# A change to a kernel

A Trainium2 kernel in raw Bass. Each change is traced through the code before it is run; then its result is given, and at the end why.

## The inputs

From the reference program:

~~~python
D_MODEL = 1024
BATCH = 1
SEQ = 1024
DEPTH = 1
CHUNK = 64
Q_BLOCK = 128
HEAD_DIM = 64
A_HEADS = 4
A_VDIM = 2 * HEAD_DIM
B_HEADS = 8
B_LEFT_CHUNKS = 8
B_BAND = (B_LEFT_CHUNKS + 1) * CHUNK
B_REL_CLIP = 128
C_HEADS = 8
T5_BUCKETS = 32
T5_MAX_DIST = 2048
N_BRANCH = 3
A_QK_W = A_HEADS * 2 * HEAD_DIM
A_V_W = A_HEADS * A_VDIM
B_W = B_HEADS * HEAD_DIM
C_W = C_HEADS * HEAD_DIM
IN_WIDTH = 2 * A_QK_W + A_V_W + 3 * B_W + 3 * C_W + C_HEADS + N_BRANCH * D_MODEL
D_FF = -(-8 * D_MODEL // (3 * 256)) * 256
RMS_EPS = 1e-6
NEG_INF = -1e30
kernel_name = "hybrid_gated_diff_band_forget_block"
_drawn_inputs = setup_inputs
def setup_inputs(seed: int = 0) -> dict:
    key = jax.random.key(seed)
    ks = jax.random.split(key, 20)
    f32 = jnp.float32
    nrm = lambda k, shape, s: jax.random.normal(k, shape, f32) * s
    return {
        "x": nrm(ks[0], (BATCH, SEQ, D_MODEL), 1.0),
        "norm_mix_g": 1.0 + nrm(ks[1], (DEPTH, D_MODEL), 0.05),
        "w_in": nrm(ks[2], (DEPTH, D_MODEL, IN_WIDTH), D_MODEL ** -0.5),
        "b_forget": jax.random.uniform(ks[3], (DEPTH, C_HEADS), f32, 2.0, 6.0),
        "diff_lambda": nrm(ks[4], (DEPTH, 4, HEAD_DIM), 0.1),
        "diff_subln_g": 1.0 + nrm(ks[5], (DEPTH, A_VDIM), 0.05),
        "t5_table": nrm(ks[6], (T5_BUCKETS, A_HEADS), 0.5),
        "b_rel_table": nrm(ks[7], (DEPTH, B_REL_CLIP + CHUNK, B_HEADS), 0.5),
        "w_br_a": nrm(ks[8], (DEPTH, A_V_W, D_MODEL), A_V_W ** -0.5),
        "w_br_b": nrm(ks[9], (DEPTH, B_W, D_MODEL), B_W ** -0.5),
        "w_br_c": nrm(ks[10], (DEPTH, C_W, D_MODEL), C_W ** -0.5),
        "w_out": nrm(ks[11], (DEPTH, D_MODEL, D_MODEL), D_MODEL ** -0.5),
        "norm_ffn_g": 1.0 + nrm(ks[12], (DEPTH, D_MODEL), 0.05),
        "w_gate_up": nrm(ks[13], (DEPTH, D_MODEL, 2 * D_FF), D_MODEL ** -0.5),
        "w_down": nrm(ks[14], (DEPTH, D_FF, D_MODEL), D_FF ** -0.5),
        "final_norm_g": 1.0 + nrm(ks[15], (D_MODEL,), 0.05),
    }
def setup_inputs(seed=0):
    import zlib
    import numpy as np
    out = dict(_drawn_inputs(seed))
    spreads = {}
    factors = {'diff_lambda': 50.801}
    for name, (base, spread) in spreads.items():
        noise = np.random.default_rng([zlib.crc32(name.encode()), seed]).standard_normal(out[name].shape)
        drawn = base * np.exp(spread * noise) if base else spread * noise
        out[name] = __import__('jax').numpy.asarray(drawn.astype(out[name].dtype))
    for name, factor in factors.items():
        out[name] = (out[name] * factor).astype(out[name].dtype)
    return out
~~~

## The kernel

This version passes the check below. Parts that the changes do not touch are left out, as marked.

~~~python
import math
from contextlib import ExitStack
import numpy as np
import concourse.bass as bass
from concourse import mybir
F32 = mybir.dt.float32
F32R = mybir.dt.float32r
ALU = mybir.AluOpType
ACT = mybir.ActivationFunctionType
AX = mybir.AxisListType
P = 128
D = 1024
T = 1024
KT = D // P
TT = T // P
HALF = 512
# ... lines 17 to 21 left out
BR_K = BR_W // P
# ... lines 23 to 46 left out
KH = KT // 2
PRODUCTS = JOINS = 7
# ... lines 49 to 51 left out
T_PARTS, T_STEPS = 2, 22
# ... lines 53 to 100 left out
def build(nc, x, norm_mix_g, w_in, b_forget, diff_lambda, diff_subln_g, t5_table, b_rel_table,
# ... lines 102 to 119 left out
    with ExitStack() as whole:
        sb = lambda name, shape, dt=F32: whole.enter_context(nc.sbuf_tensor(name, shape, dt))
        keep = dict(
# ... lines 123 to 125 left out
            gain_ffn=sb("gain_ffn", [P, KT]),
            h_hi=sb("h_hi", [P, KT, T], F32R), h_lo=sb("h_lo", [P, KT, T], F32R),
            bias=sb("bias", [P, 2, 2, T]),
# ... lines 129 to 138 left out
        keep |= {n: whole.enter_context(nc.semaphore(n)) for n in (
            "gate_raw", "up_raw", "w_summed", "w_high", "w_low", "product", "first_out", "joined", "t_sums", "t_high", "t_low")}
        ps = whole.enter_context(nc.psum_tensor("ps", [P, 8 * HALF], F32))
# ... lines 142 to 144 left out
        with ExitStack() as late:
            merged = late.enter_context(nc.sbuf_tensor("merged", [P, KT * T], F32))
            keep["act_hi"] = late.enter_context(nc.sbuf_tensor("act_hi", [P, BR_K, T], F32R))
            keep["act_lo"] = late.enter_context(nc.sbuf_tensor("act_lo", [P, BR_K, T], F32R))
            block_merge(nc, ps, keep, scratch, merged, x_tiles, w_in_k, (w_br_a, w_br_b, w_br_c), w_out)
            block_ffn(nc, ps, keep, scratch, merged, x_tiles, w_out, w_gate_up, w_down, final_norm_g, out)
# ... lines 151 to 156 left out
def block_norm(nc, ps, keep, scratch, x_tiles, norm_mix_g, w_in_k, b_forget, diff_lambda, diff_subln_g,
               t5_table, b_rel_table, norm_ffn_g, t5_onehot, rel_onehot):
    h_hi, h_lo = keep["h_hi"], keep["h_lo"]
    with ExitStack() as ctx:
        sb = lambda name, shape, dt=F32: ctx.enter_context(nc.sbuf_tensor(name, shape, dt))
        sem = lambda name: ctx.enter_context(nc.semaphore(name))
# ... lines 163 to 207 left out
        tables[0] = tuple(x[:, :] for x in tables[0])
        def turn_bank(g):
            return bank(ps, 2 + g % 4)
# ... lines 211 to 218 left out
        def _(sp):
# ... lines 220 to 233 left out
            with nc.allow_non_contiguous_dma(reason="a few hundred short runs, once"):
                sp.dma_start(keep["gain_ffn"][:, :], norm_ffn_g[0].rearrange("(k p) -> p k", p=P)).then_inc(late_loaded, 16)
# ... lines 236 to 275 left out
        def _(act):
# ... lines 277 to 288 left out
            def scale(t):
                act.wait_ge(rstd_done, 1 if t < 3 else 3)
                nc.scalar.activation(x_all[:, t, :], x_all[:, t, :], ACT.Copy, scale=rstd[:, t:t + 1]).then_inc(scaled_act, 1)
            def h_high(g):
                half, k = divmod(g, KT)
                act.wait_ge(turned, g + 1)
                nc.scalar.activation(h_hi[:, k, half * HALF:(half + 1) * HALF], turn_bank(g), ACT.Copy,
                                     scale=keep["gain_mix"][:, k:k + 1]).then_inc(h_hi_done, 1)
# ... lines 297 to 314 left out
            scale(2)
# ... lines 316 to 334 left out
            scale(7)
# ... lines 336 to 351 left out
        def _(dve):
# ... lines 353 to 357 left out
            def square(t):
                dve.wait_ge(x_loaded[t], 16)
                nc.vector.tensor_tensor_reduce(out=junk[:, 2 + t % 4 // 2, :], in0=x_all[:, t, :], in1=x_all[:, t, :], scale=1.0, scalar=0.0,
# ... lines 361 to 372 left out
            def h_low(g):
# ... lines 374 to 376 left out
                nc.vector.scalar_tensor_tensor(out=h_lo[part], in0=turn_bank(g), scalar=keep["gain_mix"][:, k:k + 1],
# ... lines 378 to 400 left out
            for j in range(2):
                nc.vector.tensor_tensor_reduce(
                    out=lam_prod[:, j, :], in0=lam_in[:, 2 * j * HD:(2 * j + 1) * HD],
                    in1=lam_in[:, (2 * j + 1) * HD:(2 * j + 2) * HD], scale=1.0, scalar=0.0,
# ... lines 405 to 428 left out
        def _(pe):
# ... lines 430 to 441 left out
            def turn_block(g, j):
                half, k = divmod(g, KT)
                return nc.tensor.transpose(turn_bank(g)[:, j * P:(j + 1) * P],
# ... lines 445 to 520 left out
def block_attention(nc, ps, keep, scratch, w_in_k, w_br_b):
    h_hi, h_lo, ident = keep["h_hi"], keep["h_lo"], keep["ident_r"][:, :].bitcast(F32)
    with ExitStack() as ctx:
        sb = lambda name, shape, dt=F32: ctx.enter_context(nc.sbuf_tensor(name, shape, dt))
        sem = lambda name: ctx.enter_context(nc.semaphore(name))
# ... lines 526 to 529 left out
        bias = keep["bias"]
# ... lines 531 to 567 left out
        turn_bank = [bank(ps, 4), bank(ps, 5)]
# ... lines 569 to 579 left out
        def turned_place(pt, b, i, m, tile, size):
            at = tiles_of(b, i)[0] + tile - keys_of(b, 2 * (i // 2))[0]
            return pt[:, m, at:at + size, (i % 2) * P:(i % 2 + 1) * P]
# ... lines 583 to 683 left out
        def _(act):
# ... lines 685 to 687 left out
            def project_out(unit, g, par):
# ... lines 689 to 697 left out
                else:
                    nc.scalar.activation(q_st[0:HD, par, 0, cols], src[0:HD, :], ACT.Copy, scale=HD ** -0.5).then_inc(proj_hi, 1)
                    nc.scalar.activation(q_st[HD:P, par, 1, cols], src[HD:P, :], ACT.Copy, scale=HD ** -0.5).then_inc(proj_hi, 1)
            def v_hi(b, c, lc, par):
                act.wait_ge(turned, c["banks"] + (lc + 1))
                if b == 0:
                    dst = v_st[:, par, 4 * lc:4 * lc + 4, 0:P]
                    src = turn_bank[lc % 2].rearrange("p (t f) -> p t f", t=4)
                else:
                    dst = v_st[:, par, 4 * lc:4 * lc + 4, :].rearrange("p t (m x f) -> p t m x f", m=2, x=2)[:, :, :, 0, :]
                    src = turn_bank[lc % 2].rearrange("p (t m f) -> p t m f", t=4, m=2)
                nc.scalar.activation(dst, src, ACT.Copy).then_inc(turned_hi, 1)
            def exp(b, c, s):
# ... lines 711 to 716 left out
                nc.scalar.activation(row, row, ACT.Exp, scale=-1.0,
                                     bias=(shift if b == 2 else neg_max)[:, s % 4:s % 4 + 1],
                                     accum_out=rowsum[:, s % 4:s % 4 + 1]).then_inc(probs_ready, 1)
            def scale_probs(b, c, s):
                row = probs_of(b, s)[:, 0:tiles_of(b, place_of(b, s)[0])[1] * P]
                act.wait_ge(rinv_ready, UPB * UNIT_OUTS + STEPS * (c["unit"] - UPB) + (s + 1))
                nc.scalar.activation(row, row, ACT.Copy, scale=rinv[:, s % 4:s % 4 + 1]).then_inc(scaled[0], 1)
            def chunks_hi(b, c, s):
                done, tile = chunks_through(b, s - 1), 0
                i, m = place_of(b, s)
                for j, size in enumerate(chunks_of(b, i)):
                    lc = done + j
                    act.wait_ge(turned, c["banks"] + (V_CHUNKS + lc + 1))
                    if b == 0:
                        if lc >= 4:
                            act.wait_ge(pv_chunk, c["chunks"] + (lc - 3))
                        nc.scalar.activation(pta_hi[:, lc % 4, 0:size * P], turn_bank[lc % 2][:, 0:size * P], ACT.Copy).then_inc(turned_hi, 1)
                    else:
                        nc.scalar.activation(turned_place(ptb_hi, b, i, m, tile, size),
                                             turn_bank[lc % 2][:, 0:size * P].rearrange("p (t q) -> p t q", q=P),
                                             ACT.Copy).then_inc(turned_hi, 1)
                    tile += size
            def o_low_a(c, i):
                act.wait_ge(pv_chunk, c["chunks"] + chunks_through(0, 2 * i + 1))
                act.wait_ge(rinv_ready, c["outs"] + (i + 1))
                nc.scalar.activation(o_low[:, i % 2 * P:(i % 2 + 1) * P], pv_bank[:, P:2 * P], ACT.Copy,
                                     scale=rinv[:, 2 * (i % 4):2 * (i % 4) + 1]).then_inc(o_low_ready, 1)
# ... lines 744 to 803 left out
        def _(dve):
# ... lines 805 to 822 left out
            def v_low(b, c, lc, par):
                dve.wait_ge(turned_hi, c["banks"] + (lc + 1))
                if b == 0:
                    hi, lo = (v_st[:, par, 4 * lc:4 * lc + 4, x * P:(x + 1) * P] for x in range(2))
                    src = turn_bank[lc % 2].rearrange("p (t f) -> p t f", t=4)
                else:
                    both = v_st[:, par, 4 * lc:4 * lc + 4, :].rearrange("p t (m x f) -> p t m x f", m=2, x=2)
                    hi, lo = (both[:, :, :, x, :] for x in range(2))
                    src = turn_bank[lc % 2].rearrange("p (t m f) -> p t m f", t=4, m=2)
                nc.vector.tensor_tensor(lo, src, hi.bitcast(F32), ALU.subtract).then_inc(turned_out, 1)
            def read_scores(b, c, s):
# ... lines 834 to 844 left out
                nc.vector.tensor_tensor_reduce(out=row_view(probs_of(b, s)[:, 0:n * P], n), in0=scores_view(s, n),
                                               in1=row_view(window, n), scale=-1.0,
# ... lines 847 to 853 left out
            def chunks_low(b, c, s):
                done, tile = chunks_through(b, s - 1), 0
                i, m = place_of(b, s)
                for j, size in enumerate(chunks_of(b, i)):
                    lc = done + j
                    dve.wait_ge(turned_hi, c["banks"] + (V_CHUNKS + lc + 1))
                    if b == 0:
                        nc.vector.tensor_tensor(pta_lo[:, lc % 4, 0:size * P], turn_bank[lc % 2][:, 0:size * P],
                                                pta_hi[:, lc % 4, 0:size * P].bitcast(F32), ALU.subtract).then_inc(turned_out, 1)
                    else:
                        nc.vector.tensor_tensor(turned_place(ptb_lo, b, i, m, tile, size),
                                                turn_bank[lc % 2][:, 0:size * P].rearrange("p (t q) -> p t q", q=P),
# ... lines 866 to 954 left out
        def _(pe):
# ... lines 956 to 992 left out
            def turn_v(c):
                pe.wait_ge(proj_out, 6 * c["unit"] + 6)
                for lc in range(V_CHUNKS):
                    for j in range(4):
                        last = nc.tensor.transpose(turn_bank[lc % 2][:, j * P:(j + 1) * P],
                                                   v_fm[:, (4 * lc + j) * P:(4 * lc + j + 1) * P], ident[:, :])
                    last.then_inc(turned, 1)
            def turn_probs(b, c, s):
# ... lines 1001 to 1009 left out
                for j, size in enumerate(chunks_of(b, i)):
                    lc = done + j
                    pe.wait_ge(turned_out, c["banks"] + (V_CHUNKS + lc - 1))
                    for x in range(size):
                        last = nc.tensor.transpose(turn_bank[lc % 2][:, x * P:(x + 1) * P],
# ... lines 1015 to 1088 left out
def block_merge(nc, ps, keep, scratch, merged, x_tiles, w_in_k, w_br, w_out):
    h_hi, h_lo, ident = keep["h_hi"], keep["h_lo"], keep["ident_r"][:, :].bitcast(F32)
    with ExitStack() as ctx:
        sb = lambda name, shape, dt=F32: ctx.enter_context(nc.sbuf_tensor(name, shape, dt))
        sem = lambda name: ctx.enter_context(nc.semaphore(name))
# ... lines 1094 to 1099 left out
        also = lambda name, shape, dt, begins: nc.alloc_sbuf_tensor_at(name, shape, dt, offset=begins)
        t_half = also("gate_t_half", [P, 6, KH, HALF], F32R, 112640)
        t_whole = also("gate_t_sum", [P, 6, KH, HALF], F32, 112640)
        h_lo_sum = also("gate_h_lo_sum", [P, KT, T], F32, 34816)
        h_hi_room = also("gate_h_hi_room", [P, KH, T], F32, 2048)
        extra = also("gate_w_more", [P, 8, HALF], F32R, 161792)
        res = keep["residual"] = also("residual", [P, TT, D], F32, 178176)
        a_in = h_lo_sum[:, 0:KH, :].rearrange("p k t -> p (k t)").rearrange("p (t f) -> p t f", t=TT)
        sq = h_hi_room[:, 0, :].rearrange("p (n f) -> p n f", n=2)
        o_tile = h_hi_room[:, 1, :].rearrange("p (n f) -> p n f", n=2)
        o_hi = [o_first_hi, keep["act_hi"], h_hi[:, KH:KT, :]]
        o_lo = [o_first_lo, keep["act_lo"], h_lo[:, KH:KT, :]]
# ... lines 1112 to 1132 left out
        gate_raw, up_raw, summed, high, low, product, first_out, joined, t_sums, t_high, t_low = (keep[n] for n in (
            "gate_raw", "up_raw", "w_summed", "w_high", "w_low", "product", "first_out", "joined", "t_sums", "t_high", "t_low"))
# ... lines 1135 to 1150 left out
        def raw(f, n):
            a, b = loaded_a[f % 2], loaded_b[f % 2]
            if n in (SUM_1, SUM_2, SUM_3):
                at = (SUM_1, SUM_2, SUM_3).index(n)
                return keep["bias"][:, 0, at // 2, at % 2 * HALF:(at % 2 + 1) * HALF]
            return {A_1: a[:, 0:HALF], A_2: a[:, HALF:D], SUM_4: b[:, 0:HALF], B_2: b[:, HALF:D]}[n]
        first_sum, up_sum, gate_sum, last_sum = (keep["bias"][:, 1, n // 2, n % 2 * HALF:(n % 2 + 1) * HALF] for n in range(4))
        in_slots = lambda w: [flat2(w[:, 0, 0:KH, :]), flat2(w[:, 0, KH:KT, :]), flat2(w[:, 1, KH:KT, :])]
# ... lines 1159 to 1161 left out
        h_block = lambda kb, half: tuple(a[:, KH * kb:KH * (kb + 1), half * HALF:(half + 1) * HALF] for a in (h_hi, h_lo))
        h11, h12, h21, h22 = (h_block(kb, half) for kb in range(2) for half in range(2))
        t1, t2, t3 = ((t_half[:, 2 * n, :, :], t_half[:, 2 * n + 1, :, :]) for n in range(3))
        t1_sum, t2_sum, t3_sum = (t_whole[:, 2 * n + 1, :, :] for n in range(3))
        t4, t4_sum = h12, h_lo_sum[:, 0:KH, HALF:T]
        ACTIVATIONS = (h11, t1, t2, t3, h21, t4, h22)
        T1_AT, T2_AT, T3_AT, T4_AT = (3, 6), (8, 10), (13, 16), (19, T_STEPS)
# ... lines 1169 to 1298 left out
        def _(act):
# ... lines 1300 to 1307 left out
            def row_high(t):
                act.wait_ge(turned, t + 1)
                nc.scalar.activation(o_hi[2][:, :, t * P:(t + 1) * P], turn_view(t), ACT.Copy,
                                     scale=keep["gain_sub"][:, :]).then_inc(o_hi_done, 1)
# ... lines 1312 to 1323 left out
            def t_hi(block, whole, at, parts=range(T_PARTS)):
                for part in parts:
                    k = slice(KH // T_PARTS * part, KH // T_PARTS * (part + 1))
                    act.wait_ge(t_sums, at[part])
                    nc.scalar.activation(block[0][:, k, :], whole[:, k, :], ACT.Copy).then_inc(t_high, 1)
# ... lines 1329 to 1363 left out
            t_hi(t1, t1_sum, T1_AT)
# ... lines 1365 to 1367 left out
            t_hi(t2, t2_sum, T2_AT)
# ... lines 1369 to 1374 left out
            t_hi(t3, t3_sum, T3_AT)
# ... lines 1376 to 1380 left out
            t_hi(t4, t4_sum, T4_AT, [0])
# ... lines 1382 to 1384 left out
            t_hi(t4, t4_sum, T4_AT, [1])
# ... lines 1386 to 1402 left out
            for q in range(TILES):
# ... lines 1404 to 1417 left out
                if SPLIT_FIRST_AT <= q < SPLIT_FIRST_AT + 2:
# ... lines 1419 to 1421 left out
                    nc.scalar.activation(keep["act_hi"][:, 2 + k, :], merged[:, k * T:(k + 1) * T], ACT.Copy).then_inc(m_high, 1)
# ... lines 1423 to 1425 left out
        def _(dve):
# ... lines 1427 to 1444 left out
            def combine(parts, part, base, whole):
                k = slice(KH // T_PARTS * part, KH // T_PARTS * (part + 1))
                dst = whole[:, k, :]
                for n in range(len(parts) - 1):
                    sign, x = parts[n + 1]
                    if n:
                        dve.wait_ge(t_sums, base + n)
                    nc.vector.tensor_tensor(dst, as_f32(parts[0][1][:, k, :]) if n == 0 else dst, as_f32(x[:, k, :]),
                                            ALU.add if sign else ALU.subtract).then_inc(t_sums, 1)
            def t_lo(block, whole, number, part):
                k = slice(KH // T_PARTS * part, KH // T_PARTS * (part + 1))
                dve.wait_ge(t_high, T_PARTS * number + part + 1)
                nc.vector.tensor_tensor(block[1][:, k, :], whole[:, k, :], block[0][:, k, :].bitcast(F32),
                                        ALU.subtract).then_inc(t_low, 1)
            def w_low(f, n):
                dve.wait_ge(high, PRODUCTS * f + n + 1)
                nc.vector.tensor_tensor(c_lo[n], raw(f, n), c_hi[n].bitcast(F32), ALU.subtract).then_inc(low, 1)
# ... lines 1462 to 1472 left out
            sum_t1 = lambda part: combine([(1, h12[0]), (0, h11[0]), (1, h12[1]), (0, h11[1])], part, 3 * part, t1_sum)
            sum_t2 = lambda part: combine([(1, h22[0]), (0, t1_sum), (1, h22[1])], part, T1_AT[1] + 2 * part, t2_sum)
            sum_t3 = lambda part: combine([(1, h22[0]), (0, h12[0]), (1, h22[1]), (0, h12[1])], part, T2_AT[1] + 3 * part, t3_sum)
            sum_t4 = lambda part: combine([(1, h21[0]), (0, t2[0]), (1, h21[1]), (0, t2[1])], part, T3_AT[1] + 3 * part, t4_sum)
# ... lines 1477 to 1481 left out
            sum_t1(0)
            sum_t1(1)
            gate_low(3)
            dve.wait_ge(t_sums, T1_AT[1])
            sum_t2(0)
            sum_t2(1)
            gate_low(4)
            sum_t3(0)
            sum_t3(1)
            gate_low(5)
            for part in range(T_PARTS):
                t_lo(t1, t1_sum, 0, part)
            for part in range(T_PARTS):
                t_lo(t2, t2_sum, 1, part)
            for part in range(T_PARTS):
                t_lo(t3, t3_sum, 2, part)
            dve.wait_ge(gate_ready, ready_count(PLAIN_GATES, 1))
            dve.wait_ge(t_low, 3 * T_PARTS)
            sum_t4(0)
            w_low(0, A_1)
            w_low(0, SUM_1)
            sum_t4(1)
            w_low(0, SUM_2)
            t_lo(t4, t4_sum, 3, 0)
            w_low(0, SUM_3)
            t_lo(t4, t4_sum, 3, 1)
            for n in range(A_2, PRODUCTS):
                w_low(0, n)
            dve.wait_ge(o_lo_done, TT)
            for f in range(GATE_PAIRS):
                prepare = (lambda *which: [w_low(f + 1, n) for n in which]) if f + 1 < GATE_PAIRS else (lambda *which: None)
# ... lines 1513 to 1527 left out
            for q in range(TILES):
# ... lines 1529 to 1535 left out
                for half in range(2):
                    cols = slice(half * HALF, (half + 1) * HALF)
                    dst = merged[:, nt * T + half * HALF:nt * T + (half + 1) * HALF]
# ... lines 1539 to 1567 left out
                if SPLIT_FIRST_AT <= q < SPLIT_FIRST_AT + 4:
                    k, which = divmod(q - SPLIT_FIRST_AT, 2)
                    if which == 0:
                        dve.wait_ge(m_high, k + 1)
                        nc.vector.tensor_tensor(keep["act_lo"][:, 2 + k, :], merged[:, k * T:(k + 1) * T],
# ... lines 1573 to 1578 left out
        def _(pe):
# ... lines 1580 to 1588 left out
            def pair(f):
                for p in range(PRODUCTS):
# ... lines 1591 to 1611 left out
                    if p in (SUM_1, SUM_2, SUM_3):
                        pe.wait_ge(t_low, T_PARTS * p)
                    if p == B_2:
                        pe.wait_ge(t_low, 4 * T_PARTS)
                    wh, wl = (c[p].rearrange("p (k n) -> p k n", k=KH) for c in (c_hi, c_lo))
                    xh, xl = ACTIVATIONS[p]
                    for k in range(KH):
                        last = three_passes(nc, bank(ps, BANK_OF[p]), wh[:, k, :], wl[:, k, :], xh[:, k, :], xl[:, k, :],
                                            k == 0, k == KH - 1)
# ... lines 1621 to 1667 left out
def block_ffn(nc, ps, keep, scratch, merged, x_tiles, w_out, w_gate_up, w_down, final_norm_g, out):
# ... lines 1669 to 1674 left out
    with ExitStack() as ctx:
        sb = lambda name, shape, dt=F32: ctx.enter_context(nc.sbuf_tensor(name, shape, dt))
        sem = lambda name: ctx.enter_context(nc.semaphore(name))
# ... lines 1678 to 1683 left out
        also = lambda name, shape, dt, begins: nc.alloc_sbuf_tensor_at(name, shape, dt, offset=begins)
        h_lo_sum = also("h_lo_sum", [P, KT, T], F32, 34816)
        bias_half = also("bias_half", [P, 4 * HALF], F32R, 67584)
        gate_half = also("gate_first_half", [P, 2 * HALF], F32R, 83968)
        merged_half = also("merged_half", [P, KT * T], F32R, 112640)
        act_lo_sum = also("act_lo_sum", [P, BR_K, T], F32, 161792)
        stage = also("hidden_stage", [P, 2, T], F32, 145408)
        KB = FT // 2
        half_block = lambda name, begins: also(name, [P, KB, HALF], F32, begins)
        a_block = [half_block("down_a_even", 200704), half_block("down_a_odd", 2048)]
        b_block = [half_block("down_b_even", 178176), half_block("down_b_odd", 24576)]
        first_product = also("down_first", [P, 4, HALF], F32, 47104)
        gain = also("last_gain", [P, D], F32, 55296)
        last_junk = also("last_square", [P, 2, D], F32, 59392)
        ring_w = also("down_ring_w", [P, RING, 2, HALF], F32R, 79872)
        ring_a = also("down_ring_a", [P, RING, 2, HALF], F32R, 112640)
        down_rows = also("down_rows", [P, 2, D], F32, 178176)
# ... lines 1701 to 1706 stand in the diff
        normed = merged[:, 0:4 * D].rearrange("p (t d) -> p t d", t=4)
        junk = merged[:, 4 * D:6 * D].rearrange("p (t d) -> p t d", t=2)
        res_loaded = keep["x_loaded"]
        gain_loaded = sem("gain_loaded")
        res_stored, hidden_stored = sem("res_stored"), [sem("hidden_stored0"), sem("hidden_stored1")]
        half_squared, half_gained = sem("half_squared"), sem("half_gained")
        half_scaled, half_begun = sem("half_scaled"), sem("half_mean_begun")
# ... lines 1714 to 1717 left out
        squared, mean_done, root_done, scaled, turned, h2_hi, h2_lo = (sem("res_" + n) for n in
            ("squared", "mean_done", "root_done", "scaled", "turned", "h_hi", "h_lo"))
        chain = sem("res_chain")
        gate_ready, up_ready, silu_done, hid_done = (sem(n) for n in
            ("ffn_gate_ready", "ffn_up_ready", "silu_done", "hid_done"))
        final_done, out_stored = sem("final_done"), sem("out_stored")
        rstd_done = sem("last_rstd")
        block_loaded = [res_loaded[0:2], res_loaded[2:4]]
        back_loaded, rows_loaded = res_loaded[4:6]
        LOADED_FROM = 32
        (total_loaded, weight_sums_stored), WHOLE_FROM = w_loaded, 16 * (OUT_GROUPS + 2)
# ... lines 1729 to 1735 stand in the diff
        gate_raw, up_raw, summed, high, low, product, first_out, joined, t_sums, t_high, t_low = (keep[n] for n in (
            "gate_raw", "up_raw", "w_summed", "w_high", "w_low", "product", "first_out", "joined", "t_sums", "t_high", "t_low"))
        P_11, P_S1, P_S3, P_S2, P_12, P_22, P_S4 = range(PRODUCTS)
        S3_AT, S1_AT, S2_AT, S4_AT = range(4)
        T1_AT_ROW, T3_AT_ROW, T2_AT_ROW, T4_AT_ROW = range(4)
        STEPS_OUT = PRODUCTS * KB
# ... lines 1742 to 1756 left out
        def turn_bank(g):
            return bank(ps, 4 * (g // KT) + g % 4)
        def out_slab(n):
            return (h_hi[:, n - 2, :], h_lo[:, n - 2, :]) if n in (2, 3) else (act_hi[:, n % 4, :], act_lo[:, n % 4, :])
        GATE_A, SUM_1, SUM_2, SUM_3, GATE_B, UP_B, SUM_4 = range(PRODUCTS)
# ... lines 1762 to 1766 left out
        raw = {GATE_A: w_raw[:, 0, 0:HALF], GATE_B: w_raw[:, 0, HALF:D], "up_a": w_raw[:, 1, 0:HALF], UP_B: w_raw[:, 1, HALF:D]}
        raw[SUM_4] = raw["up_a"]
        for n, b in ((SUM_1, 0), (SUM_2, 1), (SUM_3, 2)):
            raw[n] = keep["bias"][:, 0, b // 2, b % 2 * HALF:(b % 2 + 1) * HALF]
        quarter = lambda whole, n: whole[:, n * 2 * D:(n + 1) * 2 * D].rearrange("p (k t) -> p k t", k=KH)
        late_half = lambda a: a[:, 2:4, :].rearrange("p k (h t) -> p (k h) t", h=2)
        h_block = lambda kb, half: tuple(a[:, KH * kb:KH * (kb + 1), half * HALF:(half + 1) * HALF] for a in (h_hi, h_lo))
# ... lines 1774 to 1783 stand in the diff
        tile_number = lambda h: h - 2 + FIRST_TILE
        block = ctx.enter_context(nc.Block())
        @block.sync
        def _(sp):
            def load(kind, i, number, slot):
                sp.wait_ge(w_split, number - 1)
# ... lines 1790 to 1807 left out
            def store_hidden(h):
                sp.wait_ge(hid_done, 2 * h + 2)
# ... lines 1810 to 1824 left out
            def a_source(q, lo, hi):
                at = {P_S1: S1_AT, P_S3: S3_AT, P_S2: S2_AT, P_S4: S4_AT}.get(q)
                if at is not None:
                    return scratch["token_sums"][at, lo:hi].rearrange("k p c -> p k c")
# ... lines 1829 to 1831 left out
            def b_source(q, lo, hi):
                at = {P_S1: T1_AT_ROW, P_S3: T3_AT_ROW, P_S2: T2_AT_ROW, P_22: T4_AT_ROW}.get(q)
                if at is not None:
                    return scratch["weight_sums"][at, lo:hi].rearrange("k p c -> p k c")
# ... lines 1836 to 1853 left out
            sp.dma_start(scratch["residual"], res[:, :, :]).then_inc(res_stored, 16)
            load_tile(2)
            sp.wait_ge(res_stored, 16)
# ... lines 1857 to 1889 left out
            for q in range(P_S3, PRODUCTS):
                for part, (lo, hi) in enumerate(PARTS):
                    sp.wait_ge(s_low, STEP_FROM + 2 * (KB * (q - 2) + hi))
# ... lines 1893 to 1908 left out
        def _(pool):
            for h in TILES:
# ... lines 1911 to 1919 left out
                nc.gpsimd.tensor_tensor(raw[SUM_2], raw[SUM_1], raw[GATE_A], ALU.subtract).then_inc(summed, 1)
                if h > 2:
                    pool.wait_ge(product, PRODUCTS * (f - 1) + (SUM_3 + 1))
                nc.gpsimd.tensor_tensor(raw[SUM_3], raw[GATE_A], raw["up_a"], ALU.subtract).then_inc(summed, 1)
# ... lines 1924 to 1934 left out
        def slot_free(eng, kind):
            if kind in (G1, U1):
                eng.wait_ge(gate_ready if kind == G1 else up_ready, 2)
        @block.scalar
        def _(act):
# ... lines 1940 to 1944 left out
            def silu_part(j, halves=(0, 1)):
                for x, half in enumerate(halves):
                    n = 2 * j + x
                    act.wait_ge(gate_ready, 2 * j + half + 1)
                    if j:
                        act.wait_ge(hid_done, 2)
# ... lines 1951 to 1957 left out
            for n in range(2, 2 * OUT_GROUPS):
# ... lines 1959 to 1962 left out
                nc.scalar.activation(h_hi[:, n, :], merged[:, n * T:(n + 1) * T], ACT.Copy).then_inc(m_hi, 1)
# ... lines 1964 to 1972 left out
                c = slice(norm * TT + 4 * half, norm * TT + 4 * half + 4)
                act.wait_ge(mean_done, 2 * norm + half + 1)
                nc.scalar.activation(root[:, c], mean[:, c], ACT.Sqrt).then_inc(root_done, 1)
            def h_high(half):
                for k in range(KT):
                    g = half * KT + k
# ... lines 1979 to 1984 stand in the diff
            h_high(0)
            take_squares(range(5, 8), 0)
            take_root(1, 0)
            h_high(1)
            def t_hi(block, whole, sums_done, at):
                for part in range(T_PARTS):
                    k = slice(KH // T_PARTS * part, KH // T_PARTS * (part + 1))
                    act.wait_ge(sums_done, at[part])
                    nc.scalar.activation(block[0][:, k, :], whole[:, k, :], ACT.Copy).then_inc(t_high, 1)
            def w_high(h, n):
                f = tile_number(h)
                if h == 2:
                    act.wait_ge(gate_ready, 4)
                    if n in (SUM_2, SUM_3, SUM_4):
                        act.wait_ge(up_ready, 4)
                else:
                    act.wait_ge(product, PRODUCTS * (f - 1) + (n + 1))
                if n in (GATE_A, GATE_B):
# ... lines 2003 to 2008 left out
            def step_high(n):
# ... lines 2010 to 2017 left out
                if n == 6:
                    act.wait_ge(hid_done, 2 * FT)
                if n >= RING:
                    act.wait_ge(stepped, STEPPED_FROM + n - RING + 1)
                act.wait_ge(block_loaded[q % 2][0 if k < CUT else 1], LOADED_FROM + 32 * (q // 2 + 1))
                nc.scalar.activation(ring_a[:, n % RING, 0, :], a_block[q % 2][:, k, :], ACT.Copy).then_inc(s_high, 1)
                nc.scalar.activation(ring_w[:, (n + 2) % RING, 0, :], b_block[q % 2][:, k, :], ACT.Copy).then_inc(s_high, 1)
            def tile(h):
# ... lines 2026 to 2032 stand in the diff
                if h + 1 == FT:
                    step_high(0)
                    step_high(1)
                act.wait_ge(joined, JOINS * f + GATE0_DONE)
                nc.scalar.activation(first_sum, first_sum, ACT.Silu).then_inc(silu_done, 1)
                prepare(GATE_B, UP_B)
                prepare(SUM_4)
                if h + 1 == FT:
                    step_high(2)
                    step_high(3)
                act.wait_ge(joined, JOINS * f + GATE1_DONE)
                nc.scalar.activation(up_sum, up_sum, ACT.Silu).then_inc(silu_done, 1)
            silu_part(0)
            split_hi(FIRST_SLABS[2])
# ... lines 2047 to 2061 stand in the diff
            def copy_first_product():
                act.wait_ge(stepped, STEPPED_FROM + KB)
                for t in range(4):
                    nc.scalar.activation(first_product[:, t, :], bank(ps, t), ACT.Copy).then_inc(first_copied, 1)
            def square_half(t, half):
                if half == 0:
                    act.wait_ge(evacuated, EVACUATED_FROM + TAKEN[P_12] + t + 1)
# ... lines 2069 to 2099 left out
            for t in (6, 7):
                act.wait_ge(half_gained, t - 1)
                act.wait_ge(rstd_done, 1)
                nc.scalar.activation(total[:, t, :], total[:, t, :], ACT.Copy, scale=rstd[:, TT + t:TT + t + 1]).then_inc(half_scaled, 1)
            act.wait_ge(squared, TT + 4)
            act.wait_ge(half_squared, 4)
            for t in range(4):
# ... lines 2107 to 2114 left out
                nc.scalar.activation(total[:, t, 0:HALF], total[:, t, 0:HALF], ACT.Copy, scale=rstd[:, col]).then_inc(half_scaled, 1)
        @block.vector
        def _(dve):
# ... lines 2118 to 2134 left out
            def hid_part(j, half, ready_count):
                dve.wait_ge(up_ready, ready_count)
                dve.wait_ge(silu_done, 2 * j + half + 1)
                nc.vector.tensor_tensor(stage[:, j, half * HALF:(half + 1) * HALF], bank(ps, 2 + half), silu[:, half, :],
                                        ALU.mult).then_inc(hid_done, 1)
            def stats(half, norm):
                c = slice(norm * TT + 4 * half, norm * TT + 4 * half + 4)
                dve.wait_ge(squared, norm * TT + 4 * half + 4)
                nc.vector.tensor_scalar(mean[:, c], ssq[:, c], 1.0 / D, EPS, ALU.mult, ALU.add).then_inc(mean_done, 1)
                dve.wait_ge(mean_done, 2 * norm + half + 1)
                dve.wait_ge(root_done, 2 * norm + half + 1)
                newton_rstd(nc, link, rstd[:, c], mean[:, c], root[:, c], inv[:, c], tmp[:, c])
            def h_low(half, ks):
# ... lines 2148 to 2154 stand in the diff
                for t in tiles:
                    if half:
                        dve.wait_ge(turned, KT)
                    nc.vector.tensor_scalar(normed[:, t, :], res[:, 4 * half + t, :], rstd[:, 4 * half + t:4 * half + t + 1],
                                            None, ALU.mult).then_inc(scaled, 1)
            dve.sem_inc(w_split, 2)
            dve.sem_inc(m_lo, 2)
# ... lines 2162 to 2165 left out
            def split_merged(n):
                dve.wait_ge(m_hi, n + 1)
                nc.vector.tensor_tensor(h_lo[:, n, :], merged[:, n * T:(n + 1) * T], h_hi[:, n, :].bitcast(F32),
# ... lines 2169 to 2187 left out
            scale(0, range(0, 2))
            add_group(group, [10])
            scale(0, range(2, 4))
# ... lines 2191 to 2196 left out
            scale(1, range(4))
            h_low(1, range(KT))
            def combine(parts, part, base, whole, steps=None):
                k = slice(KH // T_PARTS * part, KH // T_PARTS * (part + 1))
                dst = whole[:, k, :]
                for n in range(len(parts) - 1) if steps is None else steps:
                    sign, x = parts[n + 1]
                    if n:
                        dve.wait_ge(t_sums, base + n)
                    nc.vector.tensor_tensor(dst, as_f32(parts[0][1][:, k, :]) if n == 0 else dst, as_f32(x[:, k, :]),
                                            ALU.add if sign else ALU.subtract).then_inc(t_sums, 1)
            def t_lo(block, whole, number, part):
                k = slice(KH // T_PARTS * part, KH // T_PARTS * (part + 1))
                dve.wait_ge(t_high, T_PARTS * (4 + number) + part + 1)
                nc.vector.tensor_tensor(block[1][:, k, :], whole[:, k, :], block[0][:, k, :].bitcast(F32),
                                        ALU.subtract).then_inc(t_low, 1)
            def w_low(h, n):
                f = tile_number(h)
                if n in (SUM_1, SUM_2):
                    dve.wait_ge(summed, 4 * f + (2 if n == SUM_1 else 4))
                if h == 2 and n == UP_B:
                    dve.wait_ge(up_ready, 4)
                dve.wait_ge(high, PRODUCTS * f + (n + 1))
                nc.vector.tensor_tensor(c_lo[n], raw[n], c_hi[n].bitcast(F32),
                                        ALU.subtract).then_inc(low, 1)
# ... lines 2222 to 2233 left out
            def sum_tokens(k):
                late = stage[:, (KB + k) % 2, :]
                dve.wait_ge(back_loaded, LOADED_FROM + 16 * (k + 1))
                dve.wait_ge(hid_done, 2 * (KB + k + 1))
# ... lines 2238 to 2240 left out
                nc.vector.tensor_tensor(back[:, 1, :], back[:, 1, :], late[:, HALF:T], ALU.add).then_inc(token_summed, 1)
                if k:
                    dve.wait_ge(back_stored, BACK_FROM + 32 * k)
                nc.vector.tensor_tensor(back_sums[:, 0, :], late[:, HALF:T], back[:, 0, :], ALU.subtract).then_inc(token_summed, 1)
                dve.wait_ge(token_summed, first + 3)
                nc.vector.tensor_tensor(back_sums[:, 1, :], late[:, 0:HALF], back_sums[:, 0, :], ALU.subtract).then_inc(token_summed, 1)
# ... lines 2247 to 2256 stand in the diff
            def tile(h):
                f, n, j = tile_number(h), 2 * h, h % 2
                prepare = (lambda *which: [w_low(h + 1, x) for x in which]) if h + 1 < FT else (lambda *which: None)
                def ready(p):
                    dve.wait_ge(product, PRODUCTS * f + (p + 1))
                def add(dst, a, p, done):
                    dve.wait_ge(joined, JOINS * f + done)
                    nc.vector.tensor_tensor(dst, a, bank(ps, BANK_OF[p]), ALU.add).then_inc(joined, 1)
                prepare(GATE_A)
# ... lines 2266 to 2271 left out
                dve.wait_ge(hid_done, n)
# ... lines 2273 to 2290 left out
                nc.vector.tensor_tensor(stage[:, j, 0:HALF], last_sum, first_sum, ALU.mult).then_inc(hid_done, 1)
                prepare(UP_B)
                if h + 1 == FT:
                    step_low(2)
                    step_low(3)
                ready(SUM_4)
                add(up_sum, up_sum, SUM_4, V_DONE)
                prepare(SUM_4)
# ... lines 2299 to 2344 stand in the diff
            sum_tokens(KB - 1)
            def evacuate(q, rows, cols, first_bank_number):
                dve.wait_ge(stepped, STEPPED_FROM + KB * (q + 1))
                for t in range(4):
                    part = total[:, rows + t, cols]
                    nc.vector.tensor_tensor(part, part, bank(ps, first_bank_number + t), ALU.add).then_inc(evacuated, 1)
# ... lines 2351 to 2414 left out
        def _(pe):
# ... lines 2416 to 2425 left out
            def tile(h):
                f = tile_number(h)
                for p in range(PRODUCTS):
                    pe.wait_ge(low, PRODUCTS * f + (p + 1))
                    if h == 2:
                        pe.wait_ge(silu_done, 4)
                        if p in (SUM_1, SUM_3):
                            pe.wait_ge(hid_done, 4)
                        if p == GATE_B:
                            pe.wait_ge(h2_lo, 2 * KT)
                    elif p == GATE_A:
# ... lines 2437 to 2440 left out
                    if h == 2 and p in (SUM_1, SUM_2, SUM_3):
                        pe.wait_ge(t_low, T_PARTS * (4 + p))
                    if h == 2 and p == UP_B:
                        pe.wait_ge(t_low, 8 * T_PARTS)
                    wh, wl = (c[p].rearrange("p (k n) -> p k n", k=KH) for c in (c_hi, c_lo))
                    xh, xl = ACTIVATIONS[p]
                    for k in range(KH):
                        last = three_passes(nc, bank(ps, BANK_OF[p]), wh[:, k, :], wl[:, k, :], xh[:, k, :], xl[:, k, :],
                                            k == 0, k == KH - 1)
                    last.then_inc(product, 1)
            def up(slab, base_bank, ready, halves=(0, 1), ks=range(KT), arrived=None):
# ... lines 2452 to 2455 left out
                for half in halves:
                    cols = slice(half * HALF, (half + 1) * HALF)
                    if j:
                        pe.wait_ge(silu_done if kind == G1 else hid_done, half + 1)
                    for k in ks:
                        if arrived is not None:
                            pe.wait_ge(h2_lo, max(arrived, half * KT + k + 1))
                        last = three_passes(nc, bank(ps, base_bank + half), wh[:, k, :], wl[:, k, :],
                                            h_hi[:, k, cols], h_lo[:, k, cols], k == 0, k == KT - 1)
                    if KT - 1 in ks:
                        last.then_inc(ready, 1)
            def turn(half, ks):
                pe.wait_ge(scaled, 4 * half + 4)
                for k in ks:
# ... lines 2470 to 2475 stand in the diff
            for kp in range(OUT_GROUPS):
                pe.wait_ge(w_split, 2 * kp + 2)
                pe.wait_ge(m_lo, 2 * kp + 2)
                ns = (2 * kp, 2 * kp + 1)
                if kp == 0:
                    pe.sem_inc(down_ready, OUTS_EARLY)
# ... lines 2482 to 2496 left out
            up(FIRST_SLABS[1], 2, up_ready, [0], range(0, 5))
            turn(1, range(0, 4))
            up(FIRST_SLABS[1], 2, up_ready, [0], range(5, KT))
            turn(1, range(4, KT))
            up(FIRST_SLABS[0], 0, gate_ready, [1], arrived=KT + 1)
            up(FIRST_SLABS[1], 2, up_ready, [1])
            up(FIRST_SLABS[2], 0, gate_ready)
            up(FIRST_SLABS[3], 2, up_ready, (1, 0))
# ... lines 2505 to 2522 left out
            for q in range(PRODUCTS):
                banks_free(q)
                tail = RING if q == PRODUCTS - 1 else 0
                for k in range(KB - tail):
                    pe.wait_ge(s_low, STEP_FROM + 2 * (KB * q + k + 1))
# ... lines 2528 to 2530 left out
                for t in range(4 if tail else 0):
                    for k in range(KB - tail, KB):
                        pe.wait_ge(s_low, STEP_FROM + 2 * (KB * q + k + 1))
# ... lines 2534 to 2563 left out
~~~

## The check

Each version is built for the chip and then run in the instruction-level simulator with its race detector on. The run must end, and the outputs must be finite and agree with the reference within bounds. A version can fail by a data race, a semaphore race, a deadlock, NaN or inf, wrong values, a read of memory that it has not written, or a refusal by the build. The simulator fills memory that was never written with NaN and refuses most reads of bytes that still belong to an earlier tile.

## Change 1, to the kernel above

~~~diff
--- before.py
+++ after.py
@@ -1701,6 +1701,9 @@
         weight_sums = also("weight_sums", [P, 4, HALF], F32, 186368)
         back = also("hidden_back", [P, 2, HALF], F32, 161792)
         back_sums = also("hidden_back_sums", [P, 2, HALF], F32, 165888)
+        h12_raw = also("h12_raw", [P, KH, HALF], F32, 210944)
+        h22_raw = also("h22_raw", [P, KH, HALF], F32, 219136)
+        t4_room = also("t4_room", [P, KH, HALF], F32, 194560)
         total = also("residual_total", [P, TT, D], F32, 145408)
         mean, root, inv, tmp, rstd = (sb("res_" + n, [P, 2 * TT]) for n in ("mean", "root", "inv", "tmp", "rstd"))
         ssq, half_mean = sb("res_ssq", [P, 2 * TT + 4]), sb("res_half_mean", [P, 4])
@@ -1729,7 +1732,7 @@
         back_stored, BACK_FROM = res_stored, 16
         stepped, STEPPED_FROM = down_ready, OUTS * OUT_GROUPS
         evacuated, EVACUATED_FROM = added, OUTS * OUT_GROUPS
-        s_high, s_low, STEP_FROM = h2_hi, h2_lo, 2 * KT
+        s_high, s_low, HIGH_FROM, STEP_FROM = h2_hi, h2_lo, 3 * KT, 2 * KT
         token_summed, weight_summed, SUMS_FROM = m_hi, m_lo, 2 * OUT_GROUPS
         first_copied, COPIED_FROM = w_hi_done, 2 * OUT_GROUPS + 4
         last_bank, BANK_FROM = gate_ready, 4
@@ -1774,10 +1777,10 @@
         h11, h12, h21, h22 = (h_block(kb, half) for kb in range(2) for half in range(2))
         t1, t2 = ((quarter(merged_half, n), quarter(merged_half, n + 1)) for n in (0, 2))
         t3, t4 = (late_half(act_hi), late_half(act_lo)), h12
-        t1_sum, t2_sum, t3_sum, t4_sum = quarter(merged, 1), quarter(merged, 3), late_half(act_lo_sum), h_lo_sum[:, 0:KH, HALF:T]
+        t1_sum, t2_sum, t3_sum, t4_sum = quarter(merged, 1), quarter(merged, 3), late_half(act_lo_sum), t4_room
         ACTIVATIONS = (h11, t1, t2, t3, h21, t4, h22)
         U_DONE, X_DONE, V_DONE, UP1_DONE, GATE0_DONE, UP0_DONE, GATE1_DONE = range(JOINS + 1, 2 * JOINS + 1)
-        T1_AT, T2_AT, T3_AT, T4_AT = (tuple(T_STEPS + n for n in at) for at in ((3, 6), (8, 10), (13, 16), (19, 22)))
+        T1_AT, T2_AT, T3_AT, T4_AT = (tuple(T_STEPS + n for n in at) for at in ((2, 4), (5, 6), (7, 8), (10, 12)))
         FIRST_TILE = GATE_PAIRS
         LAST_TILE = FIRST_TILE + 2 * (PAIRS - 1) - 1
         TILES = range(2, FT)
@@ -1979,6 +1982,12 @@
                     act.wait_ge(turned, g + 1)
                     nc.scalar.activation(h_hi[:, k, half * HALF:(half + 1) * HALF], turn_bank(g), ACT.Copy,
                                          scale=keep["gain_ffn"][:, k:k + 1]).then_inc(h2_hi, 1)
+                    if half and k % KH == KH - 1:
+                        for x in range(KH):
+                            back_k = k - KH + 1 + x
+                            act.wait_ge(h2_lo, half * KT + back_k + 1)
+                            nc.scalar.activation((h22_raw if k >= KH else h12_raw)[:, x, :], turn_bank(half * KT + back_k), ACT.Copy,
+                                                 scale=keep["gain_ffn"][:, back_k:back_k + 1]).then_inc(h2_hi, 1)
             take_squares(range(0, 4), 0)
             take_root(0, 0)
             take_squares([4], 0)
@@ -2026,7 +2035,7 @@
                 f, n = tile_number(h), 2 * h
                 prepare = (lambda *which: [w_high(h + 1, x) for x in which]) if h + 1 < FT else (lambda *which: None)
                 act.wait_ge(product, PRODUCTS * f + (GATE_A + 1))
-                act.wait_ge(hid_done, n - 1)
+                act.wait_ge(hid_done, 4 if h == 2 else n - 1)
                 nc.scalar.activation(first_sum, bank(ps, 0), ACT.Copy).then_inc(first_out, 1)
                 prepare(GATE_A, SUM_1)
                 prepare(SUM_2, SUM_3)
@@ -2047,15 +2056,16 @@
             t_hi(t1, t1_sum, t_sums, T1_AT)
             split_hi(FIRST_SLABS[3])
             t_hi(t2, t2_sum, t_sums, T2_AT)
+            t_hi(t3, t3_sum, t_sums, T3_AT)
             silu_part(1)
-            t_hi(t3, t3_sum, t_sums, T3_AT)
             w_high(2, GATE_A)
             w_high(2, SUM_1)
+            act.wait_ge(up_ready, 3)
+            t_hi(t4, t4_sum, t_sums, T4_AT)
             w_high(2, SUM_2)
             w_high(2, SUM_3)
             w_high(2, GATE_B)
             w_high(2, UP_B)
-            t_hi(t4, t4_sum, t_sums, T4_AT)
             w_high(2, SUM_4)
             for h in TILES:
                 tile(h)
@@ -2148,7 +2158,7 @@
                 for k in ks:
                     g = half * KT + k
                     part = (slice(None), k, slice(half * HALF, (half + 1) * HALF))
-                    dve.wait_ge(h2_hi, g + 1)
+                    dve.wait_ge(h2_hi, g + 1 + (KH if half and k >= KH else 0))
                     nc.vector.scalar_tensor_tensor(out=h_lo[part], in0=turn_bank(g), scalar=keep["gain_ffn"][:, k:k + 1],
                                                    in1=h_hi[part].bitcast(F32), op0=ALU.mult, op1=ALU.subtract).then_inc(h2_lo, 1)
             def scale(half, tiles):
@@ -2247,10 +2257,10 @@
             def step_low(n):
                 q = n // KB
                 k = n - KB * q
-                dve.wait_ge(s_high, STEP_FROM + 2 * n + 1)
+                dve.wait_ge(s_high, HIGH_FROM + 2 * n + 1)
                 nc.vector.tensor_tensor(ring_a[:, n % RING, 1, :], a_block[q % 2][:, k, :], ring_a[:, n % RING, 0, :].bitcast(F32),
                                         ALU.subtract).then_inc(s_low, 1)
-                dve.wait_ge(s_high, STEP_FROM + 2 * n + 2)
+                dve.wait_ge(s_high, HIGH_FROM + 2 * n + 2)
                 slot = (n + 2) % RING
                 nc.vector.tensor_tensor(ring_w[:, slot, 1, :], b_block[q % 2][:, k, :], ring_w[:, slot, 0, :].bitcast(F32),
                                         ALU.subtract).then_inc(s_low, 1)
@@ -2299,46 +2309,46 @@
                 dve.wait_ge(silu_done, n + 2)
                 nc.vector.tensor_tensor(stage[:, j, HALF:T], up_sum, gate_sum, ALU.mult).then_inc(hid_done, 1)
             dve.wait_ge(turned, 2 * KT)
-            dve.wait_ge(h2_hi, 2 * KT)
+            dve.wait_ge(h2_hi, 3 * KT)
             dve.wait_ge(h2_lo, 2 * KT)
-            sum_t1 = lambda part: combine([(1, h12[0]), (0, h11[0]), (1, h12[1]), (0, h11[1])], part, T_STEPS + 3 * part, t1_sum)
-            sum_t2 = lambda part: combine([(1, h22[0]), (0, t1_sum), (1, h22[1])], part, T1_AT[1] + 2 * part, t2_sum)
-            sum_t3 = lambda part: combine([(1, h22[0]), (0, h12[0]), (1, h22[1]), (0, h12[1])], part, T2_AT[1] + 3 * part, t3_sum)
+            sum_t1 = lambda part: combine([(1, h12_raw), (0, h11[0]), (0, h11[1])], part, T_STEPS + 2 * part, t1_sum)
+            sum_t2 = lambda part: combine([(1, h22_raw), (0, t1_sum)], part, T1_AT[1] + part, t2_sum)
+            sum_t3 = lambda part: combine([(1, h22_raw), (0, h12_raw)], part, T2_AT[1] + part, t3_sum)
+            sum_t4 = lambda part: combine([(1, h21[0]), (0, t2_sum), (1, h21[1])], part, T3_AT[1] + 2 * part, t4_sum)
             sum_t1(0)
             sum_t1(1)
             split_lo(FIRST_SLABS[2])
             dve.wait_ge(t_sums, T1_AT[1])
             sum_t2(0)
+            sum_t2(1)
+            sum_t3(0)
+            sum_t3(1)
             hid_part(0, 0, 1)
             hid_part(0, 1, 2)
             split_lo(FIRST_SLABS[3])
-            sum_t2(1)
-            sum_t3(0)
-            sum_t3(1)
+            dve.wait_ge(t_sums, T2_AT[1])
+            dve.wait_ge(res_stored, 16)
+            sum_t4(0)
+            sum_t4(1)
             for part in range(T_PARTS):
                 t_lo(t1, t1_sum, 0, part)
+            dve.wait_ge(t_sums, T4_AT[1])
             for part in range(T_PARTS):
                 t_lo(t2, t2_sum, 1, part)
-            w_low(2, GATE_A)
-            dve.wait_ge(t_sums, T3_AT[1])
             for part in range(T_PARTS):
                 t_lo(t3, t3_sum, 2, part)
-            sum_t4 = lambda part: combine([(1, h21[0]), (0, t2[0]), (1, h21[1]), (0, t2[1])], part, T3_AT[1] + 3 * part, t4_sum)
+            w_low(2, GATE_A)
             w_low(2, SUM_1)
             hid_part(1, 1, 3)
-            dve.wait_ge(up_ready, 3)
-            dve.wait_ge(t_low, 7 * T_PARTS)
-            sum_t4(0)
+            t_lo(t4, t4_sum, 3, 0)
+            t_lo(t4, t4_sum, 3, 1)
             hid_part(1, 0, 4)
             dve.wait_ge(silu_done, 4)
             dve.sem_inc(joined, JOINS)
             w_low(2, SUM_2)
             w_low(2, SUM_3)
-            sum_t4(1)
             w_low(2, GATE_B)
             w_low(2, UP_B)
-            t_lo(t4, t4_sum, 3, 0)
-            t_lo(t4, t4_sum, 3, 1)
             w_low(2, SUM_4)
             for h in TILES:
                 tile(h)
@@ -2470,6 +2480,8 @@
                     g = half * KT + k
                     if k >= 4:
                         pe.wait_ge(h2_lo, g - 3)
+                    if half and k >= KH:
+                        pe.wait_ge(h2_hi, KT + k + 1)
                     for j in range(4):
                         last = nc.tensor.transpose(turn_bank(g)[:, j * P:(j + 1) * P], normed[:, j, k * P:(k + 1) * P], ident[:, :])
                     last.then_inc(turned, 1)
~~~

### Trace

1. The hunks in order.
 - Three fixed-address tensors are added: `h12_raw` at 210944, `h22_raw` at 219136, `t4_room` at 194560, each [P, 4, 512] F32.
 - `HIGH_FROM = 3 * KT` is added as the base of `s_high`, which is `h2_hi`.
 - `t4_sum` becomes `t4_room`, and the `T*_AT` offsets shrink.
 - ACT `h_high(1)` gains eight PSUM copies into the raw tensors, each incrementing `h2_hi`.
 - ACT `tile` waits `hid_done` 4 for h = 2.
 - ACT reorders `t_hi` for t3 and t4, with `up_ready` 3 before t4.
 - DVE `h_low` waits a shifted `h2_hi`, and `step_low` uses `HIGH_FROM`.
 - The four DVE sums are rewritten and reordered.
 - PE `turn` gains a wait on `h2_hi`.

2. Space. Each new tensor is 4*512*4 = 8192 bytes. `h12_raw` covers 210944..219136, `h22_raw` 219136..227328, `t4_room` 194560..202752. The Trainium skill gives 224 KiB (229376) per partition, less DMA scratch. The passing `down_a_even` covers 200704 plus 11*512*4 = 22528, so it reaches 223232; the scratch is therefore not a fixed 16 KiB at the top. The new end is 2048 bytes below 229376. `residual` covers 178176..210944, so the raw tensors start at its end, and `weight_sums` ends at 194560, where `t4_room` starts. What the unprinted `sb` calls place above 210944 cannot be read; the addresses of `mean`, `rstd` and the others are not printed. This remains a residual risk, above all for 223232..227328.

3. `h2_hi` counts. `h_high(0)` gives 1..8. In `h_high(1)`, k = 0..3 give 9..12, the raw copies for 0..3 give 13..16, k = 4..7 give 17..20, and the raw copies for 4..7 give 21..24. `h_low` for g = 8 waits 9, for g = 11 waits 12, for g = 12 waits 13+4 = 17, for g = 15 waits 20. All match. `wait_ge(h2_hi, 3 * KT)` = 24 is the last raw copy. The first `step_high` gives 25, and `step_low(0)` waits 24+1 and 24+2. `s_low` remains on `h2_lo` with 16, whose count is unchanged.

4. Can two engines meet in a PSUM bank? For half 1 the banks are 4 + g%4. ACT's raw copy of back_k = 0 waits `h2_lo` >= 9, which is DVE's finished read of bank 4; back_k = 3 waits 12. The Trainium skill calls even two simultaneous readers of one bank and quadrant a collision, so this wait matters, and it is exact. PE's transpose for k = 4 overwrites bank 4 after `h2_lo` >= 9 and `h2_hi` >= 8+4+1 = 13, the raw copy of k = 0; k = 7 waits 16, the copy of k = 3. The second group waits `h2_lo` 13..16 in the same manner. Later use of banks 4..6 by `tile(2)` follows `low`, and DVE reaches `w_low` only after `h2_hi` 24. No collision here.

5. Do these waits form a cycle? DVE's g = 8..11 need `h2_hi` 9..12, issued before ACT waits `h2_lo` 9. PE's k = 4 needs 13, which needs only DVE g = 8. ACT's k = 4 needs `turned` 13 from PE. The chain runs forward.

6. Operands. The copy takes `turn_bank` [P, 512] F32 to SBUF [P, 512] with a per-partition scale, legal for ScalarE. `h_block(kb, half)` names h12 = (0, 1) and h22 = (1, 1); with half 1, k < 4 goes to `h12_raw` and the rest to `h22_raw`, which matches. The raw value is the unsplit product that hi + lo represented. All four slices of both tensors are written before the 24 is reached.

7. `t_sums` from 22. `sum_t1`: two steps per part, bases 22 and 24, ending 24 and 26; `T1_AT` = 24, 26. `sum_t2`: one step, ending 27, 28. `sum_t3`: 29, 30. `sum_t4`: bases 30 and 32, ending 32, 34; `T4_AT` = 32, 34. The inner wait base+1 is met by each part's first step. Signs: t1 = h12 - h11, t2 = h22 - t1, t3 = h22 - h12, t4 = h21 - t2, the old formulas.

8. In-place aliases. t1's lo shares `quarter(merged, 1)` with `t1_sum`; `sum_t2` reads it after `T1_AT[1]`, and `t_lo(t1)` follows the wait `T2_AT[1]`. t2's lo shares `quarter(merged, 3)`; `sum_t4` reads `t2_sum` after that same wait, and `t_lo(t2)` follows `T4_AT[1]`. `t_lo(t3)` waits for `t_high`. DVE's wait on `turned` 16 still precedes every write over `normed`.

9. Does `t4_room` overwrite live residual? Its offset is 16384..24576 in `res`, rows 4 and 5. DVE waits `res_stored` >= 16, the store's completion, before `sum_t4`. The scale reads of those rows finished before `turned` 16, and the squares before `rstd`. `back_stored` later counts on the same semaphore beyond 16, but its stores need later hidden tiles.

10. Is h12 overwritten while PE reads it? PE runs `up(FIRST_SLABS[3], 2, up_ready, (1, 0))`, so `up_ready` 3 marks half 1 finished, with slab 2 earlier on PE. ACT waits 3 before `t_hi(t4)`. DVE's `t_lo(t4)` follows `hid_part(1, 1, 3)`, which also waits 3, and `t_high` 15 and 16. `sum_t4` now writes `t4_room` and no longer the bytes of `h12[1]`, so removing DVE's own wait before `sum_t4` exposes nothing.

11. Queue cycles after the reordering. ACT's `t_hi(t3)` needs `t_sums` 30, which DVE issues before `hid_part(0)`. ACT's `silu_part(1)` needs `hid_done` 2 from `hid_part(0)`, whose `silu_done` 1 and 2 came from `silu_part(0)`. `split_lo(2)` follows `split_hi(2)` on ACT before `t_hi(t1)`. Beside its own split in `w_split`, PE's slab 3 needs `hid_done` 2 only. DVE's `w_low(2, GATE_A)` and SUM_1 need `w_high` issued before ACT's `up_ready` wait. `t_lo(t4)` needs ACT's t4 copy, which needs `up_ready` 3 and 34. No circle.

12. PE's `t_low` waits for SUM_1, SUM_2, SUM_3 and UP_B are 10, 12, 14, 16; DVE produces t1, t2, t3, t4 in that order from 8. ACT's `hid_done` 4 at h = 2 is supplied by `hid_part(1, 0, 4)` before DVE's `tile(2)`; it only strengthens the former 3.

13. Weighing. No fault follows from the printed lines. The riskiest new access is ACT's second read of the transposition banks, closed by `h2_lo` before it and PE's `pe.wait_ge(h2_hi, KT + k + 1)` after it. The remaining doubt is an unprinted occupant of 210944..227328. The forecast is a pass.

Verdict before the run: it passes the check (chance of passing: 75 in 100).

### Result

The version passed the check. It also gave the right result on a Trainium2 chip.

## Why change 1 passed

A near version failed with a data race:

~~~text
RaceCondition: Single-core race (core 0)
WRITE(bias) without proper synchronization with prior op READ(bias) which is DVE instruction #1714, but this WRITE is only synchronized with DVE instructions through #1711.
Prior Instruction I-14253 : DVE TensorTensor wait:S[silu_done]>=3 out=[dt.float32@hidden_stage_12275_set+1024:[[2048, 128], [1, 512]]] in=[dt.float32@ps_set+1024:[[4096, 128], [1, 512]], dt.float32@bias_set+2048:[[4096, 128], [1, 512]]] op=AluOpType.mult  update:S[hid_done]++1
[cut]
~~~

From that version to this one:

~~~diff
--- before.py
+++ after.py
@@ -2036,5 +2036,5 @@
                 prepare = (lambda *which: [w_high(h + 1, x) for x in which]) if h + 1 < FT else (lambda *which: None)
                 act.wait_ge(product, PRODUCTS * f + (GATE_A + 1))
-                act.wait_ge(hid_done, n - 1)
+                act.wait_ge(hid_done, 4 if h == 2 else n - 1)
                 nc.scalar.activation(first_sum, bank(ps, 0), ACT.Copy).then_inc(first_out, 1)
                 prepare(GATE_A, SUM_1)
~~~

The weak place is ACT's first write in `tile(2)`: `nc.scalar.activation(first_sum, bank(ps, 0), ACT.Copy)`. DVE's `hid_part(1, 1, 3)` raises `hid_done` to 3, and `hid_part(1, 0, 4)`, which reads `silu[:, 0, :]`, raises it to 4 only when it completes. The near version waited for `n - 1` = 3, which the first of these meets.

Its message fits. I-14253 waits `silu_done` >= 3, writes `hidden_stage` at +1024 and reads `bias` at +2048, so it is `hid_part(1, 0, 4)`. It is DVE #1714, and the write was ordered only through #1711. Three DVE instructions later fits `hid_part(1, 1, 3)`, the two `t_lo(t4, ...)` and then the read. The writer is cut; the `first_sum` copy is likely, being what the repaired wait guards. `product` for `GATE_A` does not help: PE waits `hid_done` 4 only for `SUM_1` and `SUM_3`.

The old kernel could wait for 3 because ACT's `t_hi(t4, ...)` waited for `t_sums` 44, and `sum_t4(1)` stood after `hid_part(1, 0, 4)` on DVE. Moving `sum_t4` earlier removed that order; `4 if h == 2 else n - 1` restores it. The deciding rule comes from the code and the message: the wait must cover the last reader.

The trace in hindsight. The forecast was right. Step 12 comes closest to the decisive line: it finds that `hid_done` 4 comes from `hid_part(1, 0, 4)`, but leaves it at "only strengthens the former 3". It never asks which read 3 leaves open, nor notes that moving `sum_t4(1)` removed the old order. Steps 4, 7, 9 and 10 close the PSUM banks, the sums, `t4_room` and h12 with correct counts.

Step 2's doubt about other occupants of 210944..227328 rested on unprinted addresses; the passing run reported no conflict there. Step 11's "PE's slab 3 needs `hid_done` 2 only" leans on partly left-out lines of `up`.

To carry over. When a sum is moved ahead of another instruction on one engine, list which waits on that sum's semaphore had also ordered that instruction's reads, and check that each later overwrite is still ordered after the last reader, by a wait that covers it.
